# A change to a kernel

A Trainium2 kernel in raw Bass. Each change is traced through the code before it is run; then its result is given, and at the end why.

## The inputs

From the reference program:

~~~python
D_MODEL = 1024
BATCH = 1
SEQ = 512
DEPTH = 1
D_MIX = D_MODEL
D_A = D_MIX // 2
D_B = D_MIX - D_A
CHUNK = 128
H_A = 4
HD_A = D_A // H_A
H_B = 4
HD_B = D_B // H_B
CONV_W = 31
D_FF = 4 * D_MODEL
IN_COLS = 2 * D_A + 2 * D_B
EPS = 1e-6
HEAD_DIM = 64
DSA_HEADS = 8
DIFF_HEADS = 4
DIFF_DIM = 64
IDX_HEADS = 8
IDX_DIM = 64
TOPK_MAX = 256
D_FF_2 = 4 * D_MODEL
ROPE_THETA = 10000.0
Q_BLOCK = 128
NEG = -1e30
DSA_W = DSA_HEADS * HEAD_DIM
DIFF_W = DIFF_HEADS * 2 * DIFF_DIM
MIX_W = DSA_W + DIFF_W
IN_SIZES = (DSA_W, DSA_W, DSA_W,
            IDX_HEADS * IDX_DIM, IDX_DIM, IDX_HEADS,
            DIFF_W, DIFF_W, DIFF_W)
IN_COLS_2 = int(sum(IN_SIZES))
SPLIT_POINTS = tuple(int(v) for v in np.cumsum(IN_SIZES)[:-1])
f32 = jnp.float32
_drawn_inputs = setup_inputs
def setup_inputs(seed=0):
    out = dict(first_inputs(seed))
    for name, value in second_inputs(seed + 1).items():
        if name != "x":
            out[name + "_2"] = value
    return out
def setup_inputs(seed=0):
    import zlib
    import numpy as np
    out = dict(_drawn_inputs(seed))
    spreads = {}
    factors = {'sgu_ln_g': 9.54,
     'sgu_ln_b': 23.607,
     'conv_ln_b': 3.391,
     'g_post_mix_2': 3.989,
     'g_pre_mlp_2': 12.617,
     'g_post_mlp_2': 45.136,
     'g_diff_sub_2': 12.129,
     'lambda_q1_2': 43.528,
     'lambda_k1_2': 200.0,
     'lambda_q2_2': 2.781,
     'sgu_b': 3.059}
    for name, (base, spread) in spreads.items():
        noise = np.random.default_rng([zlib.crc32(name.encode()), seed]).standard_normal(out[name].shape)
        drawn = base * np.exp(spread * noise) if base else spread * noise
        out[name] = __import__('jax').numpy.asarray(drawn.astype(out[name].dtype))
    for name, factor in factors.items():
        out[name] = (out[name] * factor).astype(out[name].dtype)
    return out
~~~

## The kernel

This version passes the check below. Parts that the changes do not touch are left out, as marked.

~~~python
from contextlib import ExitStack
import math
import numpy as np
import concourse.bass as bass
from concourse import mybir
F32 = mybir.dt.float32
F32R = mybir.dt.float32r
ALU = mybir.AluOpType
ACT = mybir.ActivationFunctionType
P = 128
D = 1024
S = 512
KT = D // P
TB = S // P
FF = 4 * D
FT = FF // P
FH = FT // 2
# ... lines 18 to 30 left out
SLOTS = 4
WARM_MIDDLE = 3
POOL_TILES = 2
C_GLU = 0
# ... lines 35 to 38 left out
C_IDXK = C_FF1 + 4 * FH
C_QI = C_IDXK + 1
# ... lines 41 to 46 left out
C_FF2 = C_OUT2 + 8
CHUNKS = C_FF2 + 4 * FH
# ... lines 49 to 56 left out
DIFF_TILES = DIFF_HEADS * TB
PAIRS = HEADS // 2
TILES = DIFF_TILES + PAIRS * TB
SPREAD_AT = {14: 0, 15: 1, 19: 2, 20: 3}
# ... lines 61 to 98 left out
def build(nc, a):
    ctx = ExitStack()
    with ctx:
# ... lines 102 to 113 left out
        xh = sb("xh", [P, KT, S], F32R)
        xl = sb("xl", [P, KT, S], F32R)
        raw = [sb(f"raw{i}", [P, 1024]) for i in range(SLOTS)]
        wh = [sb(f"wh{i}", [P, 1024], F32R) for i in range(SLOTS)]
        wl = [sb(f"wl{i}", [P, 1024], F32R) for i in range(SLOTS)]
        uh_at = place[0]
        uh = sb("uh", [P, FH, S], F32R)
        ul_at = place[0]
        ul = sb("ul", [P, FH, S], F32R)
        ident = sb("ident", [P, P])
        ones = sb("ones", [P, P])
        center = sb("center", [P, P])
        mask = sb("mask", [P, S])
        inv = sb("inv", [P, 2])
        eps = sb("eps", [P, TB])
        cols = sb("cols", [P, NCOLS])
        rb = sb("rb", [P, S])
        ss = sb("ss", [P, S])
        sq = [sb(f"sq{i}", [P, S]) for i in range(2)]
        sd = sb("sd", [P, 8])
# ... lines 134 to 138 left out
        ss2 = tmp[2]
# ... lines 140 to 183 left out
        bank = [ctx.enter_context(nc.psum_tensor(f"bank{i}", [P, S], F32)) for i in range(8)]
        NB = bank[7]
# ... lines 186 to 198 left out
        sums_done, sd_ready, rn_ready, bc_done, bc_used = (
            sem("sums_done"), sem("sd_ready"), sem("rn_ready"), sem("bc_done"), sem("bc_used"))
        xh_ready, xl_ready, sq_ready, sq_added = sem("xh_ready"), sem("xl_ready"), sem("sq_ready"), sem("sq_added")
# ... lines 202 to 212 left out
        mixa_high, mixa_low, mixb_high, mixb_low = (
            sem("mixa_high"), sem("mixa_low"), sem("mixb_high"), sem("mixb_low"))
# ... lines 215 to 228 left out
        ym_gained, y_scaled, y_gained, x4_ready, x4_kept = (
            sem("ym_gained"), sem("y_scaled"), sem("y_gained"), sem("x4_ready"), sem("x4_kept"))
# ... lines 231 to 282 left out
        def _(pool):
            nc.gpsimd.memset(ident[:], 0.0).then_inc(consts_ready, 1)
            nc.gpsimd.memset(mask[:], 0.0).then_inc(consts_ready, 1)
# ... lines 286 to 293 left out
            nc.gpsimd.memset(ones[:], 1.0).then_inc(consts_ready, 1)
            nc.gpsimd.memset(inv[:, 0:1], 1.0 / D).then_inc(consts_ready, 1)
            nc.gpsimd.memset(inv[:, 1:2], 1.0 / P).then_inc(consts_ready, 1)
            nc.gpsimd.memset(eps[:], EPS).then_inc(consts_ready, 1)
            nc.gpsimd.memset(gpad[:, :, 0:PAD], 0.0).then_inc(consts_ready, 1)
            def high(c):
                nc.gpsimd.tensor_scalar(wh[c][:], raw[c][:], 1.0, 1.0, ALU.mult, ALU.mult).then_inc(high_ready, 1)
# ... lines 301 to 304 left out
            for i in range(2):
# ... lines 306 to 312 left out
                nc.gpsimd.tensor_tensor(wl[0][:, half_chunk], raw[0][:, half_chunk], wh[0][:, half_chunk].bitcast(F32),
# ... lines 314 to 322 left out
            def split_rounds(first, last):
                with pool.Fori(first, last) as i:
                    for c in range(SLOTS):
                        pool.wait_ge(raw_loaded[c], i * 16 + 16)
                        pool.wait_ge(chunk_done, i * SLOTS + (c - SLOTS + 1))
                        pool.sem_inc(slot_open, 1)
                        high(c)
                        pool.wait_ge(high_ready, i * SLOTS + (c + 1))
                        low(c)
            def split_chunk(n):
                pool.wait_ge(raw_loaded[n % SLOTS], 16 * (n // SLOTS + 1))
                pool.wait_ge(chunk_done, n - SLOTS + 1)
                high(n % SLOTS)
                pool.wait_ge(high_ready, n + 1)
                low(n % SLOTS)
            def head_low2(h):
                pool.wait_ge(xh_ready, 3 * KT + h + 1)
                nc.gpsimd.tensor_tensor(xl[:, 4 + h], kept[h][:], xh[:, 4 + h].bitcast(F32), ALU.subtract
                                        ).then_inc(xl_ready, 1)
# ... lines 342 to 345 left out
            def head_low(h):
                pool.wait_ge(mixb_high, h + 1)
                nc.gpsimd.tensor_tensor(ul[:, 4 + h], tmb[2 + h % 2][:], uh[:, 4 + h].bitcast(F32), ALU.subtract
                                        ).then_inc(mixb_low, 1)
            pool_taps = [0]
            def conv_taps(n):
                for t in range(pool_taps[0], pool_taps[0] + n):
                    src, w = gpad[:, 3, t:t + S], col("conv_w", 3 * TAPS + t)
                    out = ss if t else conv_p
# ... lines 355 to 357 left out
                        pool.wait_ge(conv_pool, t)
                    nc.gpsimd.tensor_scalar(out[:], src, w, None, ALU.mult).then_inc(conv_pool if t == 0 else tap_ready, 1)
                    if t:
                        pool.wait_ge(tap_ready, t)
# ... lines 362 to 367 stand in the diff
                    nc.gpsimd.tensor_tensor(vg[:, t], vg[:, t], rows[:, ROW_LNB:ROW_LNB + S], ALU.add
                                            ).then_inc(v_done, 1)
            after_chunk = {C_GLU + 7: (lambda: glu(1),), C_V + 1: (lambda: glu(2),), C_U: (lambda: glu(3),),
                           C_U + 2: (lambda: head_low(0),), C_U + 3: (lambda: conv_taps(2),),
# ... lines 372 to 376 left out
            for n in range(SLOTS, C_FF1):
                split_chunk(n)
                for job in after_chunk.get(n, ()):
                    job()
            last_round = (C_OUT2 + 3) // SLOTS
            split_rounds(C_FF1 // SLOTS, last_round)
            for n in range(last_round * SLOTS, last_round * SLOTS + SLOTS):
                split_chunk(n)
# ... lines 385 to 392 stand in the diff
            for j in range(POOL_TILES):
                k = KT - POOL_TILES + j
                nc.gpsimd.tensor_tensor(y[:, k], y[:, k], rb[:], ALU.mult).then_inc(pool_result, 1)
                pool.wait_ge(pool_result, 2 * j + 1)
                nc.gpsimd.tensor_tensor(x[:, k], x[:, k], y[:, k], ALU.add).then_inc(pool_result, 1)
        @block.tensor
        def _(pe):
            mm = nc.tensor.matmul
            def three(out, wh_, wl_, mh, ml, start, stop):
                mm(out, wh_, mh, start=start, stop=False)
                mm(out, wh_, ml, start=False, stop=False)
                return mm(out, wl_, mh, start=False, stop=stop)
            def chunk_transposed(s, out, mh, ml, operand=None, tiles0=0, start=True, stop=True, hooks={}):
                for k in range(8):
                    if operand is not None:
                        pe.wait_ge(operand[0], operand[1] + k + 1)
                    ks = slice(k * P, k * P + P)
                    last = three(out, wh[s][:, ks], wl[s][:, ks], mh[:, tiles0 + k], ml[:, tiles0 + k],
                                 start and k == 0, stop and k == 7)
                    if k in hooks:
                        hooks[k]()
                last.then_inc(chunk_done, 1)
            def group_natural(n0, b0, before, between=()):
                for j in range(4):
                    s = (n0 + j) % SLOTS
                    pe.wait_ge(split_ready, n0 + j + 1)
                    for t in range(TB):
                        out = bank[(b0 + t) % 4][:]
                        ts = slice(t * P, t * P + P)
                        if j == 0:
                            pe.wait_ge(evacuated, before + t + 1)
                        for kk in range(2):
                            k = 2 * j + kk
                            ws = slice(kk * 512, kk * 512 + 512)
                            mm(out, xh[:, k, ts], wh[s][:, ws], start=k == 0, stop=False)
                            mm(out, xh[:, k, ts], wl[s][:, ws], start=False, stop=False)
                            last = mm(out, xl[:, k, ts], wh[s][:, ws], start=False, stop=k == 7)
# ... lines 430 to 434 left out
            def several(n0, banks, tiles0, between=None, evacuated_before=None, lag=0):
                for turn in range(8 + lag * (len(banks) - 1)):
                    for c, b in enumerate(banks):
                        k = turn - lag * c
                        if not 0 <= k < 8:
                            continue
                        s = (n0 + c) % SLOTS
                        ks = slice(k * P, k * P + P)
                        pe.wait_ge(xh_ready, tiles0 + k + 1)
                        if n0 + c == 0 and k == 0:
                            pe.wait_ge(half_split, 1)
                        if k == (4 if n0 + c == 0 else 0):
                            pe.wait_ge(split_ready, n0 + c + 1)
                        if k == 0 and evacuated_before is not None:
                            pe.wait_ge(evacuated, evacuated_before + c + 1)
                        mm(bank[b][:], wh[s][:, ks], xh[:, k], start=k == 0, stop=False)
                        mm(bank[b][:], wl[s][:, ks], xh[:, k], start=False, stop=False)
                    for c, b in enumerate(banks):
                        k = turn - lag * c
                        if not 0 <= k < 8:
                            continue
                        s = (n0 + c) % SLOTS
                        pe.wait_ge(xl_ready, tiles0 + k + 1)
                        last = mm(bank[b][:], wh[s][:, k * P:k * P + P], xl[:, k], start=False, stop=k == 7)
                        if k == 7:
                            last.then_inc(chunk_done, 1)
                    if between is not None:
                        between(turn)
            def norm_sums(i, src, which, ready, count, src2=None):
                if i >= 1:
                    pe.wait_ge(bc_used, i)
                pe.wait_ge(ready, count)
                for t in range(TB):
                    last = mm(NB[:, t:t + 1], src[:, t * P:t * P + P], inv[:, which:which + 1],
                              start=True, stop=True)
                if src2 is not None:
                    for t in range(TB):
                        last = mm(NB[:, 4 + t:5 + t], src2[:, t * P:t * P + P], inv[:, which:which + 1],
                                  start=True, stop=True)
                last.then_inc(sums_done, 1)
            def head_sums(h):
                at = 4 * (h % 2)
                if h == 0:
                    pe.wait_ge(bc_used, 8)
                elif h == 2:
                    pe.wait_ge(bc_used, 10)
                pe.wait_ge(head_sq, 5 + h)
                pe.wait_ge(eps_scaled, h + 1)
                mm(NB[:, at:at + TB], ident[:], scaled_eps[:, TB * h:TB * h + TB], start=True, stop=False)
                for t in range(TB):
                    last = mm(NB[:, at + t:at + t + 1], sq[h % 2][:, t * P:t * P + P], inv[:, 1:2],
                              start=False, stop=t == TB - 1)
# ... lines 487 to 501 stand in the diff
                    last = mm(out[:, t * P:t * P + P], r[:, t:t + 1].to_broadcast([P, P]), ident[:],
                              start=True, stop=True)
                return last
            def norm_spread(i):
                pe.wait_ge(rn_ready, i + 1)
                r = rn1[:] if i == 6 else rn[:, 4:8] if i in (9, 11) else rn[:, 0:4]
                spread(NB, r).then_inc(bc_done, 1)
            def conv_center(h):
# ... lines 510 to 512 left out
                mm(bank[4][:], center[:], conv_a[:, h % 2], start=True, stop=False)
                if h == 3:
                    pe.wait_ge(conv_pool, POOL_TAPS)
                    mm(bank[4][:], center[:], conv_p[:], start=False, stop=False)
                mm(bank[4][:], center[:], conv_o[:, h % 2], start=False, stop=True).then_inc(centered, 1)
            def mix_tokens(h):
# ... lines 519 to 522 left out
                pe.wait_ge(evacuated, E_U + h + 1)
                out = bank[h]
                bias = rows[:, ROW_BS + h * P:ROW_BS + h * P + P].unsqueeze(1).to_broadcast([P, TB, P])
                mm(out[:].rearrange("p (a b) -> p a b", a=TB), ident[:], bias, start=True, stop=False)
                for c in range(TB):
# ... lines 528 to 538 stand in the diff
            chunk_transposed(3, bank[3][:], xh, xl, hooks={1: lambda: norm_spread(0)})
            for n in range(C_GLU + 4, C_V):
                pe.wait_ge(split_ready, n + 1)
                pe.wait_ge(evacuated, n - 3)
                chunk_transposed(n % SLOTS, bank[n % 4][:], xh, xl)
            group_natural(C_V, 0, E_V - 4, between=(lambda: conv_center(0), lambda: norm_sums(1, sq[0], 1, head_sq, 1),
                                                    lambda: norm_spread(1)))
            for m in range(4):
# ... lines 547 to 549 left out
                chunk_transposed(n % SLOTS, bank[m][:], xh, xl)
                if m == 1:
                    conv_center(1)
                if m == 2:
                    norm_sums(2, sq[1], 1, head_sq, 2)
            norm_spread(2)
            for h in range(4):
                mix_tokens(h)
            def out1_first(o):
                n = C_OUT1 + o // 2
                if o % 2 == 0:
                    pe.wait_ge(split_ready, n + 1)
                if o < 4:
                    pe.wait_ge(mixa_low, o + 1)
# ... lines 564 to 573 stand in the diff
                    c, i = divmod(3 * o + k, 8)
                    n = C_OUT1 + 4 + c
                    pe.wait_ge(split_ready, n + 1)
                    if k == 0:
                        pe.wait_ge(evacuated, E_OUT1 + o + 5)
                    pe.wait_ge(mixb_low, k + 1)
                    ws = slice(i * P, i * P + P)
                    last = three(bank[o % 4][:], wh[n % SLOTS][:, ws], wl[n % SLOTS][:, ws],
                                 uh[:, 4 + k], ul[:, 4 + k], k == 0, k == 2)
# ... lines 583 to 586 left out
            def out1_last(o):
# ... lines 588 to 593 left out
                if o >= 4:
                    pe.wait_ge(xl_ready, KT + o - 3)
                ws = slice(o * P, o * P + P)
                last = three(bank[X1_BANKS[o % 4]][:], wh[n % SLOTS][:, ws], wl[n % SLOTS][:, ws], uh[:, 7], ul[:, 7],
                             True, True)
                last.then_inc(chunk_done if o == 7 else part_done, 1)
            for o in range(8):
# ... lines 601 to 603 left out
                if o == 6:
                    norm_sums(3, sq[0], 1, head_sq, 3)
                if o == 7:
                    norm_spread(3)
# ... lines 608 to 612 left out
            norm_sums(4, sq[1], 1, head_sq, 4)
            out1_heads(4, range(3))
            norm_spread(4)
# ... lines 616 to 619 left out
            def feed_forward(c0, e0, down0, xl0, ul0, i, squares, together, between=None):
                for h in range(2):
                    up0 = c0 + 2 * FH * h
                    first = 0
                    if h == 0:
                        first = 1
                        several(up0, range(together), xl0, between, evacuated_before=e0 - 4)
                        sums_at, spread_at = (0, 2) if i == 5 else (2, 4)
                        norms = {sums_at: lambda: norm_sums(i, ss, 0, sq_added, squares),
                                 spread_at: lambda: norm_spread(i)}
                        for c in range(together, 4):
                            pe.wait_ge(split_ready, up0 + c + 1)
                            pe.wait_ge(evacuated, e0 + c - 3)
                            if c == 3 and i == 5:
                                pe.wait_ge(xl_ready, xl0 + KT)
                            chunk_transposed((up0 + c) % SLOTS, bank[c][:], xh, xl,
                                             hooks=norms if c == together else {})
                    with pe.Fori(first, FH // 4) as r:
                        for c in range(4):
                            pe.wait_ge(split_ready, r * 4 + (up0 + c + 1))
                            pe.wait_ge(evacuated, r * 4 + (e0 + h * FH + c - 3))
                            chunk_transposed((up0 + c) % SLOTS, bank[c][:], xh, xl)
                    dn0 = up0 + FH
                    for c in range(4):
# ... lines 644 to 647 left out
                        chunk_transposed((dn0 + c) % SLOTS, bank[4 + o][:], uh, ul, tiles0=8 * kk,
                                         operand=(ul_ready, ul0 + h * FH + 8 * kk) if o == 0 else None,
                                         start=kk == 0, stop=kk == 1)
                    with pe.Fori(1, 4) as r:
                        for c in range(4):
                            o, kk = divmod(c, 2)
                            pe.wait_ge(split_ready, r * 4 + (dn0 + c + 1))
                            if kk == 0:
                                pe.wait_ge(down_out, r * 2 + (down0 + 8 * h + o - 1))
# ... lines 657 to 666 stand in the diff
                    N = (tb + 1) * P
                    if i in (0, 4):
                        pe.wait_ge(rope_moved[i // 4], 16 * 8)
                    if i == 0:
# ... lines 671 to 673 left out
                        pe.wait_ge(bc_used, 8)
                    if i >= 4:
                        pe.wait_ge(relu_out, i - 3)
                    r = slice(64 * (h % 2), 64 * (h % 2) + 64)
# ... lines 678 to 685 stand in the diff
            norm_spread(7)
            project(C_QI + 2, 3)
            pe.wait_ge(evacuated, E_P2 + 1)
            for t in range(TB):
                last = nc.tensor.transpose(bank[6][:, t * 32:t * 32 + 32], tmp[3][64:96, t * P:t * P + P],
                                           ident[64:96, 64:96])
            last.then_inc(wi_transposed, 1)
            project(C_QI + 3, 4)
            project(C_QD, 5)
            for m in range(1, 7):
                project(C_QD + m, 5 + m)
                logits(4 * (m - 1))
            project(C_KD + 3, 12)
            group_natural(C_VD, 1, E_P2 + 9)
            group_natural(C_VA, 1, E_VD)
            def scores(n):
# ... lines 702 to 711 left out
                for e in range(2):
                    if n:
                        pe.wait_ge(shifted, 2 * n + e - 1)
                    r = slice(64 * e, 64 * e + 64)
                    mm(bank[4 + e][:, 0:N], q[r, h, tb * P:tb * P + P], k[r, h, 0:N],
                       start=True, stop=True).then_inc(scores_done, 1)
            def turn(n):
                diff, h, tb = tile_of(n)
                for e in turns_of(n):
# ... lines 721 to 726 left out
                    for j in range(tb + 1):
                        last = nc.tensor.transpose(out[:, j * P:j * P + P], probs[2 * (n % 3) + e][:, j * P:j * P + P],
                                                   ident[:])
                    last.then_inc(turned, 1)
            def values(n):
                diff, h, tb = tile_of(n)
                t = slice(tb * P, tb * P + P)
# ... lines 734 to 739 left out
                else:
# ... lines 741 to 743 left out
                    elif tb == 0:
                        pe.wait_ge(xl_ready, 3 * KT + 4 + h - 1)
                pe.wait_ge(pT_ready, turns_to(n))
                for j in range(tb + 1):
                    b = slice(j * P, j * P + P)
                    if diff:
                        last = mm(out, vd[:, j, h * P:h * P + P], pT[n % 2][0][:, b], start=j == 0, stop=j == tb)
                        continue
                    for e in range(2):
                        c = (2 * h + e) * HD
                        last = mm(out[64 * e:64 * e + 64], va[:, j, c:c + HD], pT[n % 2][e][:, b],
                                  start=j == 0, stop=j == tb)
                last.then_inc(pv_done, 1)
            def out2_part(o, k, slot, out):
                pe.wait_ge(xl_ready, 3 * KT + (k + 4) % 8 + 1)
                ws = slice(k % 4 * 256 + o % 2 * P, k % 4 * 256 + o % 2 * P + P)
                return three(out[:], wh[slot][:, ws], wl[slot][:, ws], xh[:, k], xl[:, k], k % 4 == 0, k % 4 == 3)
            def out2_piece(piece):
                o, k = divmod(piece, 4)
                n = C_OUT2 + o // 2
                if k == 0:
# ... lines 765 to 768 left out
                    if o == 1:
                        pe.wait_ge(xl_ready, 3 * KT + DIFF_HEADS)
# ... lines 771 to 775 left out
            def project_part(c, k0, k1):
# ... lines 777 to 780 left out
                for k in range(k0, k1):
                    ks = slice(k * P, k * P + P)
                    last = three(out[:], wh[slot][:, ks], wl[slot][:, ks], xh[:, k], xl[:, k], k == 0, k == 7)
                if k1 == 8:
                    last.then_inc(chunk_done, 1)
# ... lines 786 to 808 stand in the diff
                n = C_OUT2 + 4 + m
                pe.wait_ge(split_ready, n + 1)
                if m == 0 and ks[0] == 0:
                    pe.wait_ge(xl_ready, 3 * KT + 4 + 3)
# ... lines 813 to 822 left out
            out2(1, range(3))
            out2(0, range(3, 4))
            out2(1, range(3, 4))
            out2(2, range(4))
# ... lines 827 to 838 stand in the diff
        def _(act):
            A = nc.scalar.activation
            act.dma_start(cols[:], a["cols"]).then_inc(cols_loaded, 16)
            act.wait_ge(consts_ready, 11)
            A(soft[:, 0:1], eps[:, 0:1], ACT.Sqrt).then_inc(table_loaded, 1)
            def norm_sd(i):
                act.wait_ge(sums_done, i + 1 if i < 7 else i)
# ... lines 846 to 852 stand in the diff
            squares = [0]
            def square(src, scale=1.0):
                i = squares[0]
                if i >= 2:
                    act.wait_ge(sq_added, i - 1)
                A(sq[i % 2][:], src, ACT.Square, scale=scale).then_inc(sq_ready, 1)
                squares[0] += 1
            act.wait_ge(cols_loaded, 16)
            act.wait_ge(consts_ready, 11)
            for k in range(KT):
                act.wait_ge(x_loaded[k], 16)
                A(xh[:, k], x[:, k], ACT.Copy, scale=col("norm1", k)).then_inc(xh_ready, 1)
                if k >= 2:
                    act.wait_ge(xl_ready, k - 1)
                A(xg_bank[k % 2][:], x[:, k], ACT.Copy, scale=col("norm1", k)).then_inc(xg_ready, 1)
            for k in range(KT):
                if k >= 2:
                    act.wait_ge(sq_added, k - 1)
                A(sq_bank[k % 2][:], x[:, k], ACT.Square).then_inc(sq_ready, 1)
            squares[0] += KT
# ... lines 873 to 879 left out
            def head_in(h):
                act.wait_ge(centered, h + 1)
                if h >= 2:
                    act.wait_ge(bc_used, h)
                    act.wait_ge(sums_done, h)
                A(sq[h % 2][:], bank[4][:], ACT.Square).then_inc(head_sq, 1)
                A(cm[:, h % 2], bank[4][:], ACT.Copy).then_inc(cm_ready, 1)
            def head_out(h):
                act.wait_ge(bc_used, h + 2)
# ... lines 889 to 896 left out
                A(uh[:, 4 + h], out[:], ACT.Copy).then_inc(mixb_high, 1)
# ... lines 898 to 906 left out
            def a_high(h):
                act.wait_ge(mix_used, h + 1)
                A(uh[:, h], bank[h][:], ACT.Copy).then_inc(mixa_high, 1)
# ... lines 910 to 917 left out
            A(mvs[:, :, 2:3], mvs[:, :, 1:2], ACT.Sqrt, bias=eps[:, 0:1]).then_inc(v_std, 1)
# ... lines 919 to 930 left out
            A(soft[:, 0:1], eps[:, 0:1], ACT.Sqrt).then_inc(table_loaded, 1)
# ... lines 932 to 934 left out
            A(soft[:, 0:1], eps[:, 0:1], ACT.Sqrt).then_inc(table_loaded, 1)
# ... lines 936 to 938 left out
            A(soft[:, 0:1], eps[:, 0:1], ACT.Sqrt).then_inc(table_loaded, 1)
            for k in range(KT):
                act.wait_ge(x1_ready, k + 1)
                A(xh[:, k], x1_bank[k % 4][:], ACT.Copy, scale=col("norm2", k)).then_inc(xh_ready, 1)
# ... lines 943 to 961 left out
            for k in range(KT):
                act.wait_ge(down_out, 8 + k + 1)
                A(xh[:, k], x[:, k], ACT.Copy, scale=fgp[:, k:k + 1]).then_inc(xh_ready, 1)
# ... lines 965 to 968 left out
            A(sd[:, 4:8], rn[:, 4:8], ACT.Sqrt, bias=eps[:, 0:1]).then_inc(sd_ready, 1)
# ... lines 970 to 988 left out
            def relu(i0):
                for i in range(i0, i0 + 4):
# ... lines 991 to 994 left out
                    else:
                        act.wait_ge(sq_added, 4 * KT)
# ... lines 997 to 1025 left out
            def keep_turned(n):
                diff, h, tb = tile_of(n)
                N = (tb + 1) * P
                if n >= 2:
                    act.wait_ge(pv_done, n - 1)
                else:
                    act.wait_ge(score_step, 24)
                if n == DIFF_TILES:
                    act.wait_ge(pv_done, DIFF_TILES)
                for e in turns_of(n):
                    act.wait_ge(turned, turns_to(n - 1) + e + 1)
                    A(pT[n % 2][e][:, 0:N], bank[turn_bank[e]][:, 0:N], ACT.Copy).then_inc(pT_ready, 1)
            def keep_output(h):
# ... lines 1039 to 1044 left out
                A(kept[h][:], bank[1 if h == 3 else 6][:], ACT.Copy).then_inc(o_kept, 1)
                act.wait_ge(o_kept, h + 1)
                A(sq[h % 2][:], kept[h][:], ACT.Square).then_inc(head_sq, 1)
            def head_roots(n):
# ... lines 1049 to 1058 stand in the diff
                    act.wait_ge(bc_used, 9 + h)
                    A(xh[:, 4 + h], kept[h][:] if h < 2 else NB[:], ACT.Copy).then_inc(xh_ready, 1)
                if n + 2 < TILES:
                    exp(n + 2)
# ... lines 1063 to 1072 left out
                if n == 16:
                    A(soft[:, 31:32], eps[:, 0:1], ACT.Sqrt).then_inc(table_loaded, 1)
                if n == 9:
                    head_roots(n)
                if n > DIFF_TILES + TB and n % TB == 1 or n == TILES:
                    pair = (n - DIFF_TILES - 1) // TB - (n != TILES)
                    act.wait_ge(pv_done, DIFF_TILES + TB * (pair + 1))
                    A(xh[:, pair], bank[(6, 1)[pair % 2]][:], ACT.Copy).then_inc(xh_ready, 1)
            for n in range(-2, TILES + 1):
                step(n)
            A(soft[:, 0:1], eps[:, 0:1], ACT.Sqrt).then_inc(table_loaded, 1)
            for k in range(KT):
# ... lines 1085 to 1087 left out
                square(ym[:, k])
# ... lines 1089 to 1091 left out
            def keep_x4(k):
                act.wait_ge(xl_ready, 4 * KT + k + 1)
                A(x[:, k], x4_bank[k % 3][:], ACT.Copy).then_inc(x4_kept, 1)
            for k in range(KT):
                act.wait_ge(x4_ready, k + 1)
# ... lines 1097 to 1106 stand in the diff
            for k in range(KT):
                act.wait_ge(down_out, 24 + k + 1)
                square(y[:, k])
                if k < KT - 1:
# ... lines 1111 to 1114 left out
            A(rb[:], bank[6][:], ACT.Copy).then_inc(bc_used, 1)
        @block.vector
        def _(dve):
# ... lines 1118 to 1125 left out
            squares = [0]
            lows = [0]
            def add_square(acc, first, out=None):
                i = squares[0]
                dve.wait_ge(sq_ready, i + 1)
                if first:
                    V.tensor_copy(acc[:], sq[i % 2][:]).then_inc(sq_added, 1)
                else:
                    dve.wait_ge(sq_added, i)
                    V.tensor_tensor((acc if out is None else out)[:], acc[:], sq[i % 2][:], ALU.add).then_inc(sq_added, 1)
                squares[0] += 1
            def low_part(k, src, gain):
                dve.wait_ge(xh_ready, lows[0] + 1)
                V.scalar_tensor_tensor(out=xl[:, k], in0=src, scalar=gain, in1=xh[:, k].bitcast(F32),
                                       op0=ALU.mult, op1=ALU.subtract).then_inc(xl_ready, 1)
                lows[0] += 1
            def low_of(k, src):
                dve.wait_ge(xh_ready, lows[0] + 1)
                V.tensor_tensor(xl[:, k], src, xh[:, k].bitcast(F32), ALU.subtract).then_inc(xl_ready, 1)
                lows[0] += 1
            def norm_factor(i, keep=None):
                dve.wait_ge(sd_ready, i + 1 if i < 8 else i - 1)
                if i:
                    dve.wait_ge(bc_done, i)
                V.reciprocal(rn[:, 0:TB], sd[:, 0:TB]).then_inc(rn_ready, 1)
# ... lines 1151 to 1155 left out
            for k in range(KT):
                dve.wait_ge(xh_ready, k + 1)
                dve.wait_ge(xg_ready, k + 1)
                V.tensor_tensor(xl[:, k], xg_bank[k % 2][:], xh[:, k].bitcast(F32), ALU.subtract).then_inc(xl_ready, 1)
            lows[0] += KT
            for k in range(KT):
                dve.wait_ge(sq_ready, k + 1)
                if k == 0:
                    V.tensor_copy(ss[:], sq_bank[0][:]).then_inc(sq_added, 1)
                else:
                    dve.wait_ge(sq_added, k)
                    V.tensor_tensor(ss[:], sq_bank[k % 2][:], ss[:], ALU.add).then_inc(sq_added, 1)
            squares[0] += KT
            norm_factor(0, keep=rn1)
            dve.wait_ge(bc_used, 1)
            def value(j):
                dve.wait_ge(chunk_done, C_GLU + 2 * j + 1)
                mul(gpad[:, j, PAD:], bank[(2 * j) % 4][:], rb[:]).then_inc(evacuated, 1)
            def gate(j):
                dve.wait_ge(chunk_done, C_GLU + 2 * j + 2)
# ... lines 1176 to 1211 left out
            def head_scale(h):
# ... lines 1213 to 1215 left out
                mul(tmp[2 + h % 2][:], cm[:, h % 2], NB[:]).then_inc(bc_used, 1)
# ... lines 1217 to 1237 left out
            def gated_low(h):
                dve.wait_ge(mixa_high, h + 1)
                V.tensor_tensor(ul[:, h], bank[h][:], uh[:, h].bitcast(F32), ALU.subtract).then_inc(mixa_low, 1)
            def out1_first(k):
# ... lines 1242 to 1245 left out
                V.tensor_tensor(x[:, k], bank[k % 4][:], x[:, k], ALU.add).then_inc(evacuated, 1)
            def out1_heads(k):
# ... lines 1248 to 1254 left out
                V.tensor_tensor(x[:, k], bank[k % 4][:], x[:, k], ALU.add).then_inc(evacuated, 1)
            def out1_last(k):
# ... lines 1257 to 1263 left out
                V.tensor_tensor(out, out, x[:, k], ALU.add).then_inc(x1_ready, 1)
# ... lines 1265 to 1345 left out
            def x1_square(k):
                i = squares[0]
                dve.wait_ge(sq_ready, i + 1)
                if k == 0:
                    V.tensor_copy(NB[:], sq[i % 2][:]).then_inc(sq_added, 1)
                else:
                    dve.wait_ge(sq_added, i)
                    V.tensor_tensor(NB[:] if k < KT - 1 else ss[:], sq[i % 2][:], NB[:], ALU.add).then_inc(sq_added, 1)
# ... lines 1354 to 1362 left out
            dve.wait_ge(bc_used, 6)
# ... lines 1364 to 1375 left out
            def down_loop(dn0, acc, add):
                with dve.Fori(0, 4) as r:
                    for o in range(2):
                        dve.wait_ge(chunk_done, r * 4 + (dn0 + 2 * o + 2))
                        dst = acc[:, bass.ds(r * 2 + o, 1), :].rearrange("p a n -> p (a n)")
                        if add:
                            V.tensor_tensor(dst, bank[4 + o][:], dst, ALU.add).then_inc(down_out, 1)
                        else:
                            V.tensor_copy(dst, bank[4 + o][:]).then_inc(down_out, 1)
            def down_tile(k, dn0, acc, done0):
                dve.wait_ge(chunk_done, dn0 + 2 * k + 2)
                dve.wait_ge(down_out, done0)
                V.tensor_tensor(acc[:, k], bank[4 + k % 2][:], acc[:, k], ALU.add).then_inc(down_out, 1)
# ... lines 1389 to 1408 left out
            dve.wait_ge(sd_ready, 7)
# ... lines 1410 to 1413 left out
            dve.wait_ge(sd_ready, 8)
            link(V.reciprocal(stats[:, 1, 0:4], sd[:, 4:8]))
            mul(rn1[:], stats[:, 1, 0:4], rn[:, 0:4]).then_inc(rn_ready, 2)
            dve.wait_ge(bc_used, 7)
# ... lines 1418 to 1429 left out
            V.tensor_tensor(tmb[1][0:32, :], tmp[0][0:32, :], tmp[1][0:32, :], ALU.add).then_inc(ki_ready, 1)
# ... lines 1431 to 1444 left out
            def rope_join(g, out0):
# ... lines 1446 to 1451 left out
                V.tensor_tensor(ropey[:, g % 2, 1], tmp[2][:], tmb[3][:], ALU.add).then_inc(rope_ready, 1)
# ... lines 1453 to 1494 left out
            def x3_scale(k):
                if k == 0:
                    dve.wait_ge(bc_used, 8)
# ... lines 1498 to 1529 left out
            def normalise(n):
# ... lines 1531 to 1537 left out
                if diff:
# ... lines 1539 to 1542 left out
                    V.scalar_tensor_tensor(out=p, in0=probs[slot + 1][:, 0:N], scalar=soft[:, f + 1:f + 2],
                                           in1=p, op0=ALU.mult, op1=ALU.add).then_inc(probs_ready, 1)
# ... lines 1545 to 1554 left out
            def step(n):
                if n in LOW_AT:
                    h = LOW_AT[n]
                    if h == 2:
                        dve.wait_ge(xl_ready, 3 * KT + 2)
                        lows[0] += 2
                    dve.wait_ge(xh_ready, lows[0] + 1)
                    V.tensor_tensor(xl[:, 4 + h], NB[:], xh[:, 4 + h].bitcast(F32), ALU.subtract).then_inc(xl_ready, 1)
                    lows[0] += 1
                if 0 <= n < TILES:
                    normalise(n)
                if n + 2 < TILES:
                    shift(n + 2)
                if n in (12, 18):
                    b = n // 18
                    dve.wait_ge(sd_ready, 9 + b)
                    dve.wait_ge(bc_done, 8 + 2 * b)
                    V.reciprocal(rn[:, 0:8], sd[:, 0:8]).then_inc(rn_ready, 2)
                if n in SPREAD_AT:
                    h = SPREAD_AT[n]
                    dve.wait_ge(bc_done, 9 + h)
                    V.scalar_tensor_tensor(out=kept[h][:] if h < 2 else NB[:], in0=kept[h][:], scalar=diff_gain[:],
                                           in1=NB[:], op0=ALU.mult, op1=ALU.mult).then_inc(bc_used, 1)
# ... lines 1578 to 1586 left out
            for n in range(-2, TILES + 1):
# ... lines 1588 to 1604 left out
            for k in range(KT):
                if k % 2:
                    dve.wait_ge(chunk_done, C_OUT2 + 4 + k // 2 + 1)
                else:
# ... lines 1609 to 1618 stand in the diff
                if k >= 3:
                    dve.wait_ge(x4_kept, k - 2)
                dve.wait_ge(ym_gained, k + 1)
                mul(x4_bank[k % 3][:], ym[:, k], NB[:]).then_inc(y_scaled if k < KT - 1 else bc_used, 1)
            def x4_sum(k):
                dve.wait_ge(x3_ready, k + 1)
                out = x4_bank[k % 3][:]
                if k < KT - 1:
                    dve.wait_ge(y_scaled, k + 1)
                else:
                    dve.wait_ge(bc_used, 13)
# ... lines 1630 to 1646 stand in the diff
            for k in range(KT):
                x4_low(k)
                if k < KT - 1:
# ... lines 1650 to 1657 stand in the diff
            down_loop(C_FF2 + FH, y, False)
            hidden(1, E_FF2, 2 * FH, C_FF2 + 2 * FH)
            for k in range(KT):
# ... lines 1661 to 1666 stand in the diff
            def scale_result(k):
                mul(bank[k][:], y[:, k], NB[:]).then_inc(scaled_result, 1)
            def add_result(k):
                dve.wait_ge(scaled_result, k + 1)
                V.tensor_tensor(x[:, k], bank[k][:], x[:, k], ALU.add).then_inc(result, 1)
# ... lines 1672 to 1736 left out
~~~

## The check

Each version is built for the chip and then run in the instruction-level simulator with its race detector on. The run must end, and the outputs must be finite and agree with the reference within bounds. A version can fail by a data race, a semaphore race, a deadlock, NaN or inf, wrong values, a read of memory that it has not written, or a refusal by the build. The simulator fills memory that was never written with NaN and refuses most reads of bytes that still belong to an earlier tile.

## Change 1, to the kernel above

~~~diff
--- before.py
+++ after.py
@@ -362,6 +362,14 @@
                         pool.wait_ge(conv_pool, t)
                         nc.gpsimd.tensor_tensor(conv_p[:], conv_p[:], ss[:], ALU.add).then_inc(conv_pool, 1)
                 pool_taps[0] += n
+            def x4_squares():
+                done = 5 * KT
+                pool.wait_ge(sq_ready, done + 2)
+                nc.gpsimd.tensor_tensor(ss[:], sq[0][:], sq[1][:], ALU.add).then_inc(sq_added, 2)
+                for k in range(2, KT):
+                    pool.wait_ge(sq_ready, done + k + 1)
+                    pool.wait_ge(sq_added, done + k)
+                    nc.gpsimd.tensor_tensor(ss[:], ss[:], sq[k % 2][:], ALU.add).then_inc(sq_added, 1)
             def v_shift():
                 for t in range(TB):
                     pool.wait_ge(v_gained, t + 1)
@@ -385,8 +393,13 @@
                 if n == C_OUT2 + 3:
                     head_low2(0)
                     head_low2(1)
-            split_rounds(last_round + 1, C_FF2 // SLOTS + 1)
-            split_rounds(C_FF2 // SLOTS + 1, CHUNKS // SLOTS)
+            split_rounds(last_round + 1, (C_FF2 + 3) // SLOTS)
+            second_round = (C_FF2 + 3) // SLOTS
+            for n in range(second_round * SLOTS, second_round * SLOTS + SLOTS):
+                split_chunk(n)
+                if n == C_FF2 + 3:
+                    x4_squares()
+            split_rounds(second_round + 1, CHUNKS // SLOTS)
             for n in range(CHUNKS // SLOTS * SLOTS, CHUNKS):
                 split_chunk(n)
             pool.wait_ge(bc_used, 15)
@@ -487,15 +500,14 @@
                 last.then_inc(sums_done, 1)
             def norm_sums_last(i, count):
                 pe.wait_ge(bc_used, i)
-                mm(NB[:, 0:TB], ident[:], eps[:], start=True, stop=False)
-                pe.wait_ge(sq_added, count - 2)
+                mm(NB[:], ident[:], eps[:, 0:1].to_broadcast([P, S]), start=True, stop=False)
+                mean = inv[:, 0:1].to_broadcast([P, P])
+                pe.wait_ge(sq_added, count - 1)
                 for t in range(TB):
-                    mm(NB[:, t:t + 1], ss[:, t * P:t * P + P], inv[:, 0:1], start=False, stop=False)
-                for i in range(2):
-                    pe.wait_ge(sq_ready, count - 1 + i)
-                    for t in range(TB):
-                        last = mm(NB[:, t:t + 1], sq[i][:, t * P:t * P + P], inv[:, 0:1], start=False,
-                                  stop=i == 1 and t == TB - 1)
+                    mm(NB[:, t * P:t * P + P], ss[:, t * P:t * P + P], mean, start=False, stop=False)
+                pe.wait_ge(sq_ready, count)
+                for t in range(TB):
+                    last = mm(NB[:, t * P:t * P + P], sq[1][:, t * P:t * P + P], mean, start=False, stop=t == TB - 1)
                 last.then_inc(sums_done, 1)
             def spread(out, r):
                 for t in range(TB):
@@ -528,11 +540,11 @@
                     last = mm(out[:, c * P:c * P + P], vg[:, c, h * P:h * P + P], sguw[:, h],
                               start=False, stop=c == TB - 1)
                 last.then_inc(mixed, 1)
-            def keep_warm(turns, n=S):
+            def keep_warm(turns):
                 for _ in range(turns):
-                    mm(bank[0][:, 0:n], ones[:], mask[:, 0:n], start=True, stop=True)
+                    mm(bank[0][:], ones[:], mask[:], start=True, stop=True)
             pe.wait_ge(consts_ready, 11)
-            several(C_GLU, (0, 1), 0, lag=2)
+            several(C_GLU, (0, 1), 0, lag=4)
             pe.wait_ge(split_ready, 3)
             chunk_transposed(2, bank[2][:], xh, xl, hooks={4: lambda: norm_sums(0, ss, 0, sq_added, KT)})
             pe.wait_ge(split_ready, 4)
@@ -564,10 +576,14 @@
                 else:
                     pe.wait_ge(evacuated, E_OUT1 + o - 3)
                 for k in range(4):
+                    pe.wait_ge(mixa_high, k + 1)
+                    ws = slice(k * 256 + o % 2 * P, k * 256 + o % 2 * P + P)
+                    mm(bank[o % 4][:], wh[n % SLOTS][:, ws], uh[:, k], start=k == 0, stop=False)
+                    mm(bank[o % 4][:], wl[n % SLOTS][:, ws], uh[:, k], start=False, stop=False)
+                for k in range(4):
                     pe.wait_ge(mixa_low, k + 1)
                     ws = slice(k * 256 + o % 2 * P, k * 256 + o % 2 * P + P)
-                    last = three(bank[o % 4][:], wh[n % SLOTS][:, ws], wl[n % SLOTS][:, ws], uh[:, k], ul[:, k],
-                                 k == 0, k == 3)
+                    last = mm(bank[o % 4][:], wh[n % SLOTS][:, ws], ul[:, k], start=False, stop=k == 3)
                 last.then_inc(chunk_done if o % 2 else first_even_done, 1)
             def out1_heads(o, ks):
                 for k in ks:
@@ -657,10 +673,10 @@
                             chunk_transposed((dn0 + c) % SLOTS, bank[4 + o][:], uh, ul, tiles0=8 * kk,
                                              start=kk == 0, stop=kk == 1)
             feed_forward(C_FF1, E_FF1, 0, KT, 0, 5, 2 * KT, 3, lambda turn: out1_last(4 + turn) if turn < 4 else None)
-            def project(n, u, operand=None):
+            def project(n, u, operand=None, hooks={}):
                 pe.wait_ge(split_ready, n + 1)
                 pe.wait_ge(evacuated, E_P2 + u - 3)
-                chunk_transposed(n % SLOTS, bank[u % 4][:], xh, xl, operand=operand)
+                chunk_transposed(n % SLOTS, bank[u % 4][:], xh, xl, operand=operand, hooks=hooks)
             def logits(i0):
                 for i in range(i0, i0 + 4):
                     tb, h = 1 + i // HEADS, i % HEADS
@@ -678,8 +694,7 @@
                     mm(bank[4 + i % 4][:, 0:N], qi[r, h // 2, tb * P:tb * P + P], ki[r, 0:N],
                        start=True, stop=True).then_inc(logit_done, 1)
             project(C_IDXK, 0, operand=(xl_ready, 2 * KT))
-            norm_sums(6, ss, 0, sq_added, 4 * KT, src2=ss2)
-            project(C_QI, 1)
+            project(C_QI, 1, hooks={0: lambda: norm_sums(6, ss, 0, sq_added, 4 * KT, src2=ss2)})
             norm_spread(6)
             project(C_QI + 1, 2)
             pe.wait_ge(bc_used, 7)
@@ -786,23 +801,25 @@
             def step(n):
                 if n + 2 < TILES:
                     scores(n + 2)
-                if n in SPREAD_AT:
+                if n in SPREAD_AT and SPREAD_AT[n] < 3:
                     h = SPREAD_AT[n]
-                    pe.wait_ge(*((xl_ready, 3 * KT + 3) if h == 3 else (bc_used, 8 + h)))
+                    pe.wait_ge(bc_used, 8 + h)
                     norm_spread(8 + h)
                 if n < 17:
                     project_part(*part_at(n))
                 for piece in pieces_at(n):
                     out2_piece(piece)
-                if n == 17:
-                    head_sums(2)
-                    head_sums(3)
                 if 0 <= n < TILES:
                     turn(n)
+                if n in SPREAD_AT and SPREAD_AT[n] == 3:
+                    pe.wait_ge(xl_ready, 3 * KT + 3)
+                    norm_spread(11)
                 if n >= 1:
                     values(n - 1)
                 if n in (5, 9):
                     head_sums(n // 4 - 1)
+                if n in (16, 17):
+                    head_sums(n - 14)
             for n in range(-2, TILES + 1):
                 step(n)
             def out2(m, ks):
@@ -827,12 +844,10 @@
             out2(3, range(4))
             pe.wait_ge(evacuated, E_OUT2 + 8 + 5)
             norm_sums_last(12, 5 * KT)
-            keep_warm(1, S // 2)
             norm_spread(12)
             keep_warm(WARM_MIDDLE)
             feed_forward(C_FF2, E_FF2, 16, 4 * KT, 2 * FH, 13, 6 * KT, 3)
             norm_sums_last(14, 7 * KT)
-            keep_warm(1, S // 2)
             norm_spread(14)
             spread(bank[6], rn[:, 0:4]).then_inc(last_spread, 1)
         @block.scalar
@@ -846,7 +861,7 @@
                 A(sd[:, 0:TB], NB[:, 0:TB], ACT.Sqrt, bias=eps[:, 0:1]).then_inc(sd_ready, 1)
             def norm_sd_last(i):
                 act.wait_ge(sums_done, i)
-                A(sd[:, 0:TB], NB[:, 0:TB], ACT.Sqrt).then_inc(sd_ready, 1)
+                A(sd[:, 0:TB], NB[:].rearrange("p (a b) -> p a b", a=TB)[:, :, 0], ACT.Sqrt).then_inc(sd_ready, 1)
             def norm_rb(i, out):
                 act.wait_ge(bc_done, i + 1)
                 A(out[:], NB[:], ACT.Copy).then_inc(bc_used, 1)
@@ -1049,10 +1064,10 @@
                 act.wait_ge(sums_done, n // 8 * 2 + 7)
                 A(sd[:, 0:8], NB[:, 0:8], ACT.Sqrt).then_inc(sd_ready, 1)
             def step(n):
+                if 0 <= n < TILES:
+                    keep_turned(n)
                 if n == 17:
                     head_roots(n)
-                if 0 <= n < TILES:
-                    keep_turned(n)
                 if n in HIGH_AT:
                     h = HIGH_AT[n]
                     act.wait_ge(chunk_done, C_OUT2)
@@ -1097,10 +1112,14 @@
                 A(xh[:, k], x4_bank[k % 3][:], ACT.Copy, scale=col("pre_mlp", k)).then_inc(xh_ready, 1)
                 if k:
                     keep_x4(k - 1)
+                if k >= 2:
+                    act.wait_ge(x4_kept, k - 1)
+                    square(x[:, k - 2])
+            act.wait_ge(x4_kept, KT - 1)
+            square(x[:, KT - 2])
             keep_x4(KT - 1)
-            for k in range(KT):
-                act.wait_ge(x4_kept, k + 1)
-                square(x[:, k])
+            act.wait_ge(x4_kept, KT)
+            square(x[:, KT - 1])
             norm_sd(13)
             norm_rb(13, rb)
             hidden(E_FF2, 2 * FH)
@@ -1609,10 +1628,12 @@
                     dve.wait_ge(even_out_done, 4 + k // 2 + 1)
                 V.tensor_tensor(ym[:, k], bank[OUT2_BANKS[k % 4]][:], ym[:, k], ALU.add).then_inc(evacuated, 1)
                 if 0 < k < KT - 1:
-                    add_square(bank[4], k == 1, ss if k == KT - 2 else None)
+                    add_square(bank[4], k == 1)
+                if k == KT - 2:
+                    add_square(bank[4], False, ss)
             norm_factor(12)
-            dve.sem_inc(sq_added, 2)
-            squares[0] += 2
+            dve.sem_inc(sq_added, 1)
+            squares[0] += 1
             def x4_scale(k):
                 if k == 0:
                     dve.wait_ge(bc_done, 13)
@@ -1630,17 +1651,6 @@
                 V.tensor_tensor(out, out, x[:, k], ALU.add).then_inc(x4_ready, 1)
             def x4_low(k):
                 low_part(k, x4_bank[k % 3][:], col("pre_mlp", k))
-            def x4_square(k):
-                i = squares[0]
-                dve.wait_ge(sq_ready, i + 1)
-                if k == 0:
-                    dve.wait_ge(x4_kept, KT - 2)
-                    V.tensor_copy(bank[6][:], sq[i % 2][:]).then_inc(sq_added, 1)
-                else:
-                    dve.wait_ge(sq_added, i)
-                    V.tensor_tensor(bank[6][:] if k < KT - 1 else ss[:], sq[i % 2][:], bank[6][:], ALU.add
-                                    ).then_inc(sq_added, 1)
-                squares[0] += 1
             x4_scale(0)
             x4_sum(0)
             x4_scale(1)
@@ -1650,8 +1660,7 @@
                     x4_sum(k + 1)
                 if k < KT - 2:
                     x4_scale(k + 2)
-            for k in range(KT):
-                x4_square(k)
+            squares[0] += KT
             norm_factor(13)
             dve.wait_ge(bc_used, 14)
             hidden(0, E_FF2, 2 * FH, C_FF2)
@@ -1661,6 +1670,8 @@
                 down_tile(k, C_FF2 + 3 * FH, y, 24)
                 if 0 < k < KT - 1:
                     add_square(ss, k == 1)
+                if k == KT - 2:
+                    add_square(ss, False)
             norm_factor(14)
             dve.wait_ge(bc_done, 15)
             dve.wait_ge(y_gained, KT)
~~~

### Trace

1. Hunks in order.
   - New Pool helper `x4_squares` (sq, ss, sq_ready, sq_added).
   - The second Pool round becomes `split_chunk` calls, which have no `slot_open` increment.
   - `norm_sums_last` fills all of NB and takes seven squares from ss and one from sq[1].
   - `keep_warm` loses its width; `several(C_GLU)` goes to lag 4.
   - `out1_first` does its uh products first, behind mixa_high.
   - `project` gains hooks; norm_sums(6) moves inside C_QI.
   - PE `step`: head_sums(2) and (3) go to the ends of steps 16 and 17, and norm_spread(11) goes behind turn(20).
   - ACT reads sd at stride 128, runs keep_turned(17) before head_roots(17), and interleaves the x4 squares with keep_x4.
   - DVE gains one more add for ym and for y, uses sem_inc 1, and loses x4_square.

2. Do the counts of sq_added agree? Before ym they stand at 32. For ym, k=1 copies square 32, k=2..6 add squares 33..37, and the second call at k=6 writes `ss = bank[4] + sq[0]` for square 38. That gives 39. PE waits `sq_added >= count - 1` = 39 and `sq_ready >= 40`, then reads sq[1], and 39 % 2 = 1. All eight squares are counted once. `dve.sem_inc(sq_added, 1)` gives 40, and it follows norm_factor(12), whose sd_ready wait follows sums_done. So the sequencer increment cannot overtake the last add, and sq[1] is free.

3. x4 squares: ACT square 40 waits for 39 and square 41 waits for 40. Pool waits sq_ready 42, writes ss and adds 2, giving 42. Square 42 waits for 41 and square 43 for 42, both met by an add that has read both buffers. For k=2, Pool waits sq_ready 43 and sq_added 42, leaving 43. Square 44 waits for 43. For k=7, Pool waits 48 and 47, leaving 48. norm_sums(13) waits for 6*KT = 48. Each Pool add waits for its predecessor, so the dependency is covered.

4. Can ss be overwritten early? Pool's first write follows sq_ready 42, hence square 41, hence sq_added 40, hence PE's finished read of ss. The next DVE write is the copy for y square 48. ACT issues that square after norm_sd(13), which follows PE's read at sums_done 13. Pool's increment 48 therefore precedes DVE's 49, and no wait is met by either at random. ss and sq are SBUF tensors, so the Pool operands are legal.

5. Does ACT read kept tiles? In trip k=2 it keeps x4 tile 1, waits x4_kept 1 and squares x[:, 0]. In trip 7 it keeps tile 6, waits 6 and squares tile 5. The tail waits 7 and 8 for tiles 6 and 7. Every tile is squared once, in order.

6. Does Pool's position make a cycle? DVE's x4_scale(k) waits for x4_kept, ACT waits for Pool's adds, and Pool must first split C_FF2+3. That split waits chunk_done >= C_FF2, which is the finished out2 work. No FF2 matmul is needed. The range `second_round*SLOTS .. +4` contains C_FF2+3 by its floor division, so the helper is called. Rounds before and after meet without a gap. PE's chunk C_FF2+3 finds its weights split before the hook asks for 48. This closes.

7. slot_open: four increments go. Its waiters, if any, are in left-out lines. The printed earlier `last_round` block and the chunks below C_FF1 also omit the increment, so nothing printed fails. The question remains undecided rather than a fault.

8. NB values: ident against broadcast eps puts EPS in all 512 columns, one 2 KiB bank, with start=True. Each block adds sum over p of ss[p, tP+m]/D, equal across n. The block widths are 128. No later matmul has start=True in the group. `NB[:].rearrange(...)[:, :, 0]` gives columns 0, 128, 256, 384, shape [P, 4], matching sd[:, 0:4]. EPS is already in the sum and that ACTIVATE has no bias. `bc_used >= 12`, behind the wait on `evacuated` just ahead of it, and `>= 14` guard the whole bank as they guarded four columns. The spread follows rn_ready, after the sd read.

9. The y end: k=1..6 handle squares 48..53, and the extra call handles 54 after `down_out` 31 lets ACT square y[:, 6]. This gives 55, which is count-1 for 56. Square 55 is in sq[1]. ACT needs no DVE work from k=7 for square 54 in the printed lines; 1111 to 1114 are left out, and 1111 sits between squares 53 and 54. For ym the corresponding ACT lines are also left out.

10. Lag 4: turns run 0..11. Chunk 0 waits half_split at k=0 and split_ready 1 at k=4. Chunk 1 starts in turn 4 behind split_ready 2. chunk_done rises at turns 7 and 11, in chunk order. Banks 0 and 1 hold separate groups.

11. out1_first: bank[o] is still freed by the retained mixa_low wait. The products wh·uh, wl·uh and wh·ul are all present for k=0..3. start is at the first only, and stop at the last. mixa_high k+1 is ACT's write of uh[:, k], so the new early read is covered.

12. C_QI hook: after k=0 the sums go to NB while the chunk accumulates in bank[1], so neither clears the other's bits. The wait on sq_added 32 previously stood just before; the two waits now ahead of it are on earlier splits and evacuations. No cycle appears.

13. Attention steps. head_sums(2) at step 16 needs bc_used 10, which DVE's step 15 gives after norm_spread(9). head_sums(3) uses columns 4:8. Its start clears bits but not the closed columns 0:4, as the Trainium skill (PSUM) states. No NB write falls between.
   ACT's keep_turned(17) needs PE turn(17), now ahead of head_sums(3). head_roots(17) waits sums_done 11 at the end of PE step 17. That step's values(16) needs ACT step 16 only. DVE reads sd in step 18 after normalise(18). The former ACT order required head_sq 8 before its step 17, so keep_output(3) is already past.

14. norm_spread(11) behind turn(20): turn(20) needs normalise(20), which DVE performs before waiting bc_done 12. shift(22) needs scores(22), issued first. Could a step 20 piece need xl_ready 28? pieces_at is left out. In the former order such a piece stood before turn(20), with ACT's keep_turned(20) behind that turn, so it would have blocked a high copy made in step 20 or later; a step 19 copy is not excluded by printed lines.

15. Removed x4_square also took DVE's sq_ready and x4_kept waits. DVE next passes norm_factor(13), whose sd_ready follows all eight squares and copies, so later bank writes remain ordered.

16. Forecast: no printed fault is found. The riskiest new access is Pool's write of ss, closed by `pool.wait_ge(sq_ready, done + 2)` behind the square that waits sq_added 40. The residual risk is a hang through unseen waits on slot_open or the pieces. A pass is expected.

Verdict before the run: it passes the check (chance of passing: 80 in 100).

### Result

The version passed the check. It also gave the right result on a Trainium2 chip.

## Why change 1 passed

A near version failed with a data race:

~~~text
RaceCondition: Single-core race (core 0)
READ(x_49) without proper synchronization with prior op WRITE(x_49) which is Activation instruction #440, but this READ is only synchronized with Activation instructions through #439.
Prior Instruction I-6031 : ACT Activation wait:S[xl_ready]>=33 out=[dt.float32@x_49_set:[[4096, 128], [1, 512]]] in=[dt.float32@bank4_set:[[512, 128], [1, 512]], 0, 1, 0] func=ActivationFunctionType.Copy  update:S[x4_kept]++1
Current Instruction I-6037 : ACT Activation wait:S[sq_added]>=39 out=[dt.float32@sq0_75_set:[[512, 128], [1, 512]]] in=[dt.float32@x_49_set:[[4096, 128], [1, 512]], 0, 1, 0] func=ActivationFunctionType.Square  update:S[sq_ready]++1
~~~

From that version to this one:

~~~diff
--- before.py
+++ after.py
@@ -1114,5 +1114,7 @@
                     keep_x4(k - 1)
                 if k >= 2:
+                    act.wait_ge(x4_kept, k - 1)
                     square(x[:, k - 2])
+            act.wait_ge(x4_kept, KT - 1)
             square(x[:, KT - 2])
             keep_x4(KT - 1)
~~~

The easiest place to break is the new order on ScalarE. `keep_x4(k)` writes `x[:, k]`, and `square(x[:, k - 2])` now reads an earlier tile a few instructions later on the same queue. Trip 2 keeps tile 1, then `act.wait_ge(x4_kept, k - 1)` asks for 1, the completion of `keep_x4(0)`, before tile 0 is squared. The tail asks for `KT - 1` = 7 before tile 6 and `KT` = 8 before tile 7.

The near version lacks the waits ahead of tiles 0 to 6. Its message names `keep_x4(0)` by `xl_ready` >= 33 (4*8+0+1) and square 40 by `sq_added` >= 39. It says the read is ordered only through #439, one short of #440. Likely #439 is the `xh` copy of tile 1, known complete through `keep_x4(1)`'s wait on `xl_ready` 34. Trips 3 and 5 to 7 would also be one short: `x4_ready` k+1 implies only `x4_kept` k-2, through the wait in `x4_scale` (not run).

The deciding rule comes from the message: queue order on ScalarE does not order a read after a write.

The sums moved to Pool also hold. `pool.wait_ge(sq_ready, done + 2)` is 42, so square 41 and its wait for `sq_added` 40 precede the first write of `ss`. The increments then run 42 to 48.

The trace in hindsight. The forecast was right. Step 5 decided it: its recount gives `x4_kept` 1 for tile 0, 6 for tile 5 in trip 7, then 7 and 8 in the tail. It tied the waits to the tiles but did not state that ScalarE's own queue order would be insufficient. Step 16 ranked Pool's write of `ss` as riskiest, while the near fault was ScalarE's read of `x`. One phrase is false: step 1 says that ACT reads `sd` at stride 128, while the code reads `NB` at that stride and writes `sd`, as step 8 has it. 

Step 7 (waiters on `slot_open`) and step 14 (`pieces_at`, `HIGH_AT`) rested on left-out lines. Step 9 also noted unseen ScalarE lines. The passing run settles that none of these hangs or races in the simulator, and the separate chip run gave the right result.

To carry over. When a ScalarE read of a tile is moved up among the ScalarE writes of neighbouring tiles, check for each trip and for the tail that a wait or an explicit drain covers that tile's own write.
